# A change to a kernel

A Trainium2 kernel in raw Bass. Each change is traced through the code before it is run; then its result is given, and at the end why.

## The inputs

From the reference program:

~~~python
D_MODEL = 1024
BATCH = 1
SEQ = 256
DEPTH = 1
CHUNK = 64
N_ATTN_HEADS = 8
HEAD_DIM = 64
D_ATTN = N_ATTN_HEADS * HEAD_DIM
D_LRU = D_MODEL - D_ATTN
N_LRU_BLOCKS = 8
LRU_BLOCK = D_LRU // N_LRU_BLOCKS
CONV_WIDTH = 4
LRU_C = 8.0
N_IDX_HEADS = 8
IDX_DIM = 64
TOPK_MAX = 256
Q_BLOCK = 128
NUM_BUCKETS = 32
MAX_DISTANCE = 128
D_FF = 2816
N_MOD = 9
EPS = 1e-6
SPLIT_SIZES = (D_ATTN, D_ATTN, D_ATTN, N_IDX_HEADS * IDX_DIM, IDX_DIM, N_IDX_HEADS, D_LRU, D_LRU)
D_IN = sum(SPLIT_SIZES)
DEPTH_2 = 2
HGRN_WIDTH = D_MODEL // 4
HGRN_HEADS = HGRN_WIDTH // HEAD_DIM
HGRN_KEY_DIM = HEAD_DIM
HGRN_VAL_DIM = HEAD_DIM
HGRN_KEY_WIDTH = HGRN_HEADS * HGRN_KEY_DIM
HGRN_CHUNK = 64
ATTN_WIDTH = 3 * D_MODEL // 8
ATTN_HEADS = ATTN_WIDTH // HEAD_DIM
DILATED_PAIRS = ((128, 1), (512, 4), (2048, 16))
ATTN_BLOCK = 128
MAX_DISTANCE_2 = 2048
SSM_WIDTH = D_MODEL - HGRN_WIDTH - ATTN_WIDTH
SSM_HEADS = SSM_WIDTH // HEAD_DIM
SSM_GROUPS = 2
SSM_STATE = 128
SSM_CONV = 4
def setup_inputs(seed=0):
    out = dict(first_inputs(seed))
    for name, value in second_inputs(seed + 1).items():
        if name != "x":
            out[name + "_2"] = value
    return out
def setup_inputs(seed=0):
    import zlib
    import numpy as np
    out = dict(_drawn_inputs(seed))
    spreads = {}
    factors = {'lru_conv_b': 3.131,
     'lru_b_a': 8.0,
     'lru_b_i': 8.0,
     'hgrn_norm_w_2': 8.0,
     'q_norm_w_2': 8.0,
     'k_norm_w_2': 8.0,
     'rel_bias_2': 5.023,
     'ssm_conv_b_2': 3.081,
     'ssm_d_2': 8.0,
     'ssm_norm_w_2': 3.837,
     'ffn_norm_w_2': 8.0,
     'peer_w_query_2': 3.271,
     'peer_sub_keys_2': 3.271,
     'peer_down_2': 3.576,
     'peer_up_2': 3.219}
    for name, (base, spread) in spreads.items():
        noise = np.random.default_rng([zlib.crc32(name.encode()), seed]).standard_normal(out[name].shape)
        drawn = base * np.exp(spread * noise) if base else spread * noise
        out[name] = jnp.asarray(drawn.astype(out[name].dtype))
    for name, factor in factors.items():
        out[name] = (out[name] * factor).astype(out[name].dtype)
    return out
~~~

## The kernel

This version passes the check below. Parts that the changes do not touch are left out, as marked.

~~~python
from contextlib import ExitStack
import math
import numpy as np
import concourse.bass as bass
from concourse import mybir
AF = mybir.ActivationFunctionType
ALU = mybir.AluOpType
AX = mybir.AxisListType
F32 = mybir.dt.float32
F32R = mybir.dt.float32r
U32 = mybir.dt.uint32
T = 256
# ... lines 13 to 26 left out
N_TILES = {"ffn": 3 * NFF, "mix": 33, "hyb": 36, "peer": 264}
FIRST = {}
for _s in STAGES:
    FIRST[_s] = sum(N_TILES[s.rstrip("012")] for s in STAGES[:len(FIRST)])
TILES = sum(N_TILES[s.rstrip("012")] for s in STAGES)
LOWS = {
    "ffn1": ((1, ("dve",)), (3, ("pool",)), (63, ("dve", "dve", "dve", "dve", "dve", "pool")), (66, ("dve",))),
# ... lines 34 to 40 stand in the diff
ADA_AT = {o: n for n, o in enumerate(ADA_ORDER)}
ADA_FIRST = 16
ADA_HALF = 10
ADA_SLOTS = (10, 4)
# ... lines 45 to 49 left out
BESIDE = {
# ... lines 51 to 58 left out
    "peer": (("search", tuple(range(8, 68))), ("gates", tuple(range(70, 134)))),
# ... lines 60 to 76 left out
def beside(stage):
    score = [[] for _ in range(N_TILES[kind_of(stage)])]
    for name, slots in BESIDE[stage if stage in BESIDE else kind_of(stage)]:
        for r in slots:
            score[r].append(name)
# ... lines 82 to 90 left out
def rr(ap):
    return ap.bitcast(F32R)
# ... lines 93 to 97 left out
def half(h):
    return slice(64 * (h % 2), 64 * (h % 2) + 64)
# ... lines 100 to 121 left out
    def tick(self, kind, *key, by=1):
        name = SEMAPHORE.get(kind, kind)
        self.now[name] = n = self.now.get(name, 0) + by
        assert self.value.setdefault((kind, key), n) == n, (kind, key)
        return self.sem(kind), by
# ... lines 127 to 131 left out
class Memory:
    def __init__(self, nc, ctx, cols, consts):
        self.nc, self.cols, self.consts = nc, cols, consts
        ctx.enter_context(nc.sbuf_tensor("arena", [128, COLS], F32))
# ... lines 136 to 138 left out
        self.at, self.end = 0, COLS
        self.raw = [self.get(1024) for _ in range(NRAW)]
        self.hi = [self.get(1024) for _ in range(NSPLIT)]
        self.lo = [self.get(1024) for _ in range(NSPLIT)]
# ... lines 143 to 149 stand in the diff
        self.mod = self.get(72)
        self.lb, self.sp4, self.nw = self.get(12), self.get(4), self.get(4)
        self.scales = self.get3(3, 8)
        self.work_at = self.at
# ... lines 154 to 166 left out
    def get(self, n):
        if self.hole is not None and self.at < self.hole + 2 * D and self.at + n > self.hole:
            self.at = self.hole + 2 * D
        at = self.at
        self.at += -(-n // 8) * 8
        assert self.at <= self.end, (self.at, n)
        return self.tensor(at, n)
    def get3(self, k, n):
        return self.get(k * n).rearrange("p (k n) -> p k n", k=k)
# ... lines 176 to 188 left out
    def const(self, name, con_hyb=None):
        o, n = self.consts[name]
        if o >= self.consts["_first"]:
            return con_hyb[:, o - self.consts["_first"]:o - self.consts["_first"] + n]
        return self.con[:, o:o + n]
class Place:
    pass
def ffn_memory(M, stage):
    m = Place()
    M.begin(M.work_at, COLS - 1024 * (1 + ADA_SLOTS[0 if stage == "ffn1" else 1]))
    m.hid_hi, m.hid_lo = M.get3(NFF, T), M.get3(NFF, T)
    m.row = M.get(1024)
# ... lines 201 to 226 left out
    m.row = M.get(1024)
# ... lines 228 to 246 left out
def hyb_memory(M, stage):
# ... lines 248 to 260 left out
    hi, lo = M.get3(3, T), M.get3(3, T)
# ... lines 262 to 275 left out
def peer_memory(M, stage):
    m = Place()
    m.C = M.tensor(M.work_at, 128 * T).rearrange("p (n t) -> p n t", n=128)
    hole, M.hole = M.hole, None
    M.begin(M.work_at + 128 * T)
    m.keep = M.get3(3, T)
    m.temp = M.get3(2, T)
    m.waiting = [M.get3(8, 32) for _ in range(2)]
    M.hole = hole
# ... lines 285 to 289 left out
    m.chosen = [M.get(2048).bitcast(U32) for _ in range(2)]
    m.place, m.out3 = M.get3(2, 128).bitcast(U32), M.get3(3, 128)
    assert M.at <= M.work_at + 128 * T
    M.hole = None
    M.begin(M.x_at)
    m.o1 = [M.get3(4, 128) for _ in range(2)]
# ... lines 296 to 301 left out
    M.hole = hole
    return m
PLACES = {"ffn": ffn_memory, "mix": mix_memory, "hyb": hyb_memory, "peer": peer_memory}
class Kernel:
    def __init__(self, nc, ctx, dram, tiles, cols, consts):
        self.nc, self.dram, self.tiles = nc, dram, tiles
        self.S = Signals(nc, ctx)
        self.M = Memory(nc, ctx, cols, consts)
        self.place = {s: PLACES[kind_of(s)](self.M, s) for s in STAGES}
        self.banks = [ctx.enter_context(nc.psum_tensor(f"bank{k}", [128, 512], F32))[:, :] for k in range(8)]
        self.bank = {}
class Lane:
    own = None
    def __init__(self, e, K):
        self.e, self.K, self.S, self.M = e, K, K.S, K.M
# ... lines 317 to 320 left out
    def wait_ge(self, kind, *key):
        if self.S.counting:
            return
        name, v = SEMAPHORE.get(kind, kind), self.S.value[kind, key]
        if self.met.get(name, 0) < v:
            self.met[name] = v
            self.e.wait_ge(self.S.sem(kind), v)
# ... lines 328 to 333 left out
    def after_low(self, k):
        self.wait_ge("lo_" + LOW[k], k)
    def hi(self, k):
# ... lines 337 to 358 left out
    def taken(self):
        self.i += 1
        return self.i - 1
    def used(self):
        if self.ahead_first:
            self.ahead()
            self.step()
        else:
            self.step()
            self.ahead()
    def linear(self, n=1):
        for _ in range(n):
            self.taken()
            self.used()
# ... lines 373 to 412 left out
        M, l = self.M, self.name[-1]
# ... lines 414 to 421 left out
        m, M = self.m, self.M
# ... lines 423 to 425 left out
    def gate_counts(self, n):
        return 0 if n < 64 else n - 63 if n < 126 else 64
# ... lines 428 to 453 left out
class Tensor(Lane):
    def __init__(self, e, K):
        super().__init__(e, K)
        self.free = [(b, []) for b in K.banks]
    def take(self):
        bank, freed = self.free.pop(0)
        for event in freed:
            self.wait_ge(*event)
        return bank
    def give(self, bank, *freed):
        self.free.append((bank, freed))
# ... lines 465 to 469 left out
    def weights(self, k):
        return rr(self.M.hi[k % NSPLIT]), rr(self.M.lo[k % NSPLIT])
    def transposes(self, name, src, chunks, ready, freed):
        order, n = in_turn(chunks)
        banks = [self.take() for _ in range(n)]
        for t in range(2):
            for i in order:
                self.wait_ge(*ready(t, chunks[i]))
                o = 256 * (i // n) + 128 * t
                x = self.e.transpose(banks[i % n][:, o:o + 128], src(t, chunks[i]), self.M.const("ident"))
                if t and i + n >= len(chunks):
                    x.then_inc(*self.S.tick("turned", self.s, name, i % n))
        for b in range(n):
            self.K.bank["turned", self.s, name, b] = banks[b]
            self.give(banks[b], freed([c for i, c in enumerate(chunks) if i % n == b][-1]))
    def features(self):
        M = self.M
        shifted = kind_of(self.name) in ("ffn", "mix")
        self.transposes("x", lambda t, k: M.xn[:, t, 128 * k:128 * (k + 1)], list(range(8)),
                        lambda t, k: ("xn", self.s, t, k // 4),
                        lambda k: ("feature", self.s, "x", k) if shifted else ("h_lo", self.s, "x", k))
        if self.s:
            self.ahead()
    def linear_T(self, out):
        M, k = self.M, self.taken()
        hi, lo = self.weights(k)
        self.after_low(k)
        for c in range(8):
            self.wait_ge("h_lo", self.s, "x", c)
            w = slice(128 * c, 128 * (c + 1))
            x = self.mm3(out, (hi[:, w], lo[:, w]), (rr(M.hhi[:, c]), rr(M.hlo[:, c])), c == 0, c == 7)
        x.then_inc(*self.S.tick("tile", k))
        self.used()
        return k
    def pair(self, name, freed, n=2):
        bank = self.take()
        self.K.bank[name] = bank
# ... lines 507 to 512 stand in the diff
        n = 1024 // cols
        for q in range(8 // n):
            k = self.taken()
            hi, lo = self.weights(k)
            self.after_low(k)
            for i in range(n):
                c = n * q + i
                w = slice(cols * i, cols * (i + 1))
                self.wait_ge("h_lo", self.s, "x", c)
                for t in range(2):
                    h = slice(128 * t, 128 * (t + 1))
                    x = self.mm3(banks[t][:, 0:cols], (rr(M.hhi[:, c, h]), rr(M.hlo[:, c, h])), (hi[:, w], lo[:, w]),
                                 c == 0, c == 7)
            x.then_inc(*self.S.tick("tile", k))
            self.used()
        for t in range(2):
            self.give(banks[t], freed[t])
    def contract(self, n, freed, lead=3):
        taken = [self.take() for _ in range(4)]
        banks = self.K.bank["sums", self.s] = [taken[0:2], taken[2:4]]
        def product(t, m, j, part, k):
            hi, lo, event = part
            self.wait_ge(*event)
            self.after_low(k)
            whi, wlo = self.weights(k)
            q, c = slice(128 * t, 128 * (t + 1)), slice(512 * m, 512 * (m + 1))
            return self.mm3(banks[t][m], (hi[:, q], lo[:, q]), (whi[:, c], wlo[:, c]), j == 0, j == n - 1)
        for j in range(n - lead):
            part, k = self.part(j), self.taken()
# ... lines 542 to 545 left out
            self.used()
        tail = [(self.part(n - lead + i), self.taken()) for i in range(lead)]
# ... lines 548 to 559 left out
        for t in range(2):
            for m in range(2):
                self.give(banks[t][m], (freed, self.s, t, m))
    def start(self):
        M, e = self.M, self.e
        self.wait_ge("c_in")
        self.wait_ge("c_ones")
        for m in range(2):
            bank = self.take()
# ... lines 569 to 574 left out
    def rows(self):
        M = self.M
        yield
        bank = self.take()
        self.K.bank["rows", self.s] = bank
        self.wait_ge("gate", self.s)
        self.e.transpose(bank[0:8, 0:128], M.tiny(self.name, "gate", 8), M.const("ident")).then_inc(
# ... lines 582 to 610 left out
    def attention(self, heads, q, k, ready, pause, v, v_ready):
        s, K, M = self.s, self.K, self.M
        groups, parts = score_groups(heads), turn_parts(heads)
        obanks, pending = {}, []
        def scores(g):
            t, lists = groups[g]
            n = 128 * (t + 1)
            banks = [self.take() for _ in lists]
# ... lines 619 to 655 left out
        M, m, e = self.M, self.m, self.e
# ... lines 657 to 673 left out
        bank = self.take()
# ... lines 675 to 706 left out
    def mix(self):
        M, m, e, K = self.M, self.m, self.e, self.K
# ... lines 709 to 714 left out
        bank = self.take()
# ... lines 716 to 723 left out
        for g, (t, lists) in enumerate(score_groups(8)):
# ... lines 725 to 727 left out
            banks = [self.take() for _ in range(2)]
# ... lines 729 to 752 left out
    def levels(self):
        m, e = self.m, self.e
        steps = (0, 1, 2, 4, 8, 16, 32, 64, 128)
        def product(n):
            h = steps[n]
            banks = [self.take() for _ in range(2)]
# ... lines 759 to 785 left out
    def norms(self, i):
        m = self.m
        bank = self.take()
# ... lines 789 to 791 left out
        self.e.matmul(bank, self.M.const("heads", m.con_hyb), flat(m.sq[:, 2 * i:2 * i + 2]), start=True, stop=True).then_inc(
# ... lines 793 to 797 left out
        M, m = self.M, self.m
# ... lines 799 to 832 left out
    def decays(self):
        M, m, e = self.M, self.m, self.e
        bank = self.take()
# ... lines 836 to 844 left out
        for pair in range(3):
# ... lines 846 to 848 left out
            self.wait_ge("decay_w", self.s, pair)
            for i, hh in enumerate((2 * pair, 2 * pair + 1)):
# ... lines 851 to 854 left out
                if i:
                    x.then_inc(*self.S.tick("decay0", self.s, pair))
                x = e.matmul(b1[:, 128 * i:128 * (i + 1)], wi[:, 128:256], ut, start=True, stop=True)
            x.then_inc(*self.S.tick("decay1", self.s, pair))
# ... lines 859 to 863 left out
        bank = self.take()
# ... lines 865 to 881 left out
    def ssm(self):
        M, m, e, s = self.M, self.m, self.e, self.s
# ... lines 884 to 903 left out
        for t in range(2):
# ... lines 905 to 914 left out
            self.give(bank, ("ssm_sum", s, t))
        yield
        yield
    def hyb(self, l):
        M, m, s = self.M, self.m, self.s
# ... lines 920 to 922 left out
        self.pair(("hf", s), [("hyb_sigmoid", s)])
        self.pair(("hq", s), [("hyb_q", s)])
        for i in range(3):
            self.pair(("aqk", s, i), [("qk_square", s, i)])
        self.pair(("dt_in", s), [("dt_copy", s)], 1)
        self.linear_N(("av", s), [("hyb_vh", s, 0, 0), ("hyb_vh", s, 0, 1)])
        self.linear_N(("hg", s), [("hyb_raw", s, 0), ("hyb_raw", s, 1)])
        for i in SSM_PAIRS:
            self.pair(("sx", s, i), [("hyb_xp", s, i)], 1 if i == 2 else 2)
        self.linear_N(("z", s), [("hyb_z", s, 0), ("hyb_z", s, 1)], 256)
        def part(j):
# ... lines 934 to 939 left out
            if name == "attention":
                return rr(m.att_hi[k]), rr(m.att_lo[k]), ("h_lo", s, name, k)
            return rr(M.hhi[:, k]), rr(M.hlo[:, k]), ("h_lo", s, name, k)
        self.part = part
        self.contract(8, "x_new")
    def search(self):
        M, m, e, s = self.M, self.m, self.e, self.s
        for t in range(2):
            for g in range(4):
                bank = self.take()
# ... lines 950 to 957 left out
                yield
                yield
                self.give(bank, ("keys_read", s, t, 2 * g + 1))
            bank = self.take()
            self.K.bank["table", s, t] = bank
            e.matmul(bank[:, 0:256], M.const("ident"), M.const("iota")[:, 0:16].unsqueeze(1).to_broadcast([128, 16, 16]),
                     start=True, stop=True).then_inc(*self.S.tick("table", s, t))
            self.give(bank, ("chosen", s, t, 1))
            for _ in range(17):
                yield
            bank = self.take()
            self.K.bank["found", s, t] = bank
            self.wait_ge("found", s, t, 2)
            for j in range(3):
                x = e.transpose(bank[:, 128 * j:128 * (j + 1)], m.out3[:, j], M.const("ident"))
            x.then_inc(*self.S.tick("found_turned", s, t))
            self.give(bank, ("kept", s, t))
            yield
    def gate_product(self, g):
        m = self.m
        bank = self.take()
        self.K.bank["gates", self.s, g] = bank
        self.wait_ge("one_hot1", self.s, g)
        for j in range(4):
            x = self.e.matmul(bank[:, 128 * j:128 * (j + 1)], m.o2[g % 2][:, j], m.o1[g % 2][:, j], start=True, stop=True)
# ... lines 983 to 993 stand in the diff
        for i in range(4):
            self.pair(("pq", s, i), [("peer_q", s, i)])
        self.tasks = {"search": self.search(), "gates": self.gates()}
# ... lines 997 to 1003 stand in the diff
        self.part = lambda j: (rr(m.his[peer_ring(j // 4)][:, j % 4]), rr(m.los[peer_ring(j // 4)][:, j % 4]),
                               ("up_lo", s, j // 4))
        self.contract(128, "x_new")
def peer_ring(n):
    return 0 if n == 0 else 1 + (n - 1) % 2
class Scalar(Lane):
    own = "act_own"
    def hi(self, k):
        M = self.M
# ... lines 1013 to 1015 left out
        self.e.activation(rr(M.hi[k % NSPLIT]), M.raw[k % NRAW], AF.Copy).then_inc(*self.S.tick("hi", k))
    def start(self):
        M = self.M
# ... lines 1019 to 1022 left out
        M, n = self.M, self.n_ada
# ... lines 1024 to 1029 left out
    def squares(self, s, t, halves=(0, 1)):
        M = self.M
        ss = self.norm_of(s, f"x_ss{t}", 2)
        for m in halves:
            c = slice(512 * m, 512 * (m + 1))
# ... lines 1035 to 1041 left out
    def shifted(self, k):
        M, s = self.M, self.s
# ... lines 1044 to 1046 left out
        if k >= 4:
            self.wait_ge("h_lo", s, "x", k - 4)
# ... lines 1049 to 1053 left out
    def plain(self, name, chunks):
        s, hi = self.s, self.split_dest(name)[0]
        n = -(-len(chunks) // 2)
        for i, k in enumerate(chunks):
            self.wait_ge("turned", s, name, i % n)
            if i >= n:
                self.wait_ge("h_lo", s, name, chunks[i - n])
# ... lines 1061 to 1081 left out
    def rows(self):
        yield
        self.wait_ge("gate_turned", self.s)
        self.e.activation(self.m.row[0:8, 0:128], self.K.bank["rows", self.s][0:8, 0:128], AF.Copy).then_inc(
# ... lines 1086 to 1113 left out
        M, e = self.M, self.e
# ... lines 1115 to 1143 left out
    def hidden_part(self, j):
        m, s = self.m, self.s
        self.wait_ge("hidden", s, j)
        self.e.activation(rr(m.hid_hi[:, j]), m.hd[j % 3], AF.Copy).then_inc(*self.S.tick("hidden_hi", s, j))
# ... lines 1148 to 1173 left out
        m, s, M, K = self.m, self.s, self.M, self.K
# ... lines 1175 to 1190 left out
    def recurrence(self):
        M, m, e = self.M, self.m, self.e
# ... lines 1193 to 1216 left out
        e.activation(m.th, m.a2, AF.Ln, bias=M.const("tiny")).then_inc(*self.mark())
# ... lines 1218 to 1229 left out
        e.activation(rs, self.K.bank["lru_norm"][:, 0:256], AF.Ln, scale=1.0 / 512, bias=M.const("eps")).then_inc(
# ... lines 1231 to 1234 left out
        for c in range(4):
            self.wait_ge("lru_scaled", c)
            e.activation(rr(m.rec_hi[:, c]), m.xc[:, c], AF.Copy).then_inc(*self.S.tick("lru_hi", c))
# ... lines 1238 to 1261 left out
    def two(self, dst, event, k, func=AF.Copy, **kw):
        self.linear(2)
        self.wait_ge("tile", self.i - 1)
        self.e.activation(dst, self.K.bank[k].rearrange("p (c t) -> p c t", c=2), func, **kw).then_inc(*self.S.tick(*event))
    def recurrent(self, i):
        M, m, e, bank = self.M, self.m, self.e, self.K.bank["xl", i]
# ... lines 1268 to 1274 left out
    def mix(self):
        M, m, e, K, dram = self.M, self.m, self.e, self.K, self.K.dram
# ... lines 1277 to 1286 left out
        bank = K.bank["ki",]
# ... lines 1288 to 1304 left out
        for i in range(4):
            dst = (m.qT, m.kT)[i // 2]
# ... lines 1307 to 1341 left out
    def norms(self, i):
# ... lines 1343 to 1345 left out
        self.e.activation(rs, self.K.bank["norm", s, i], AF.Ln, scale=1.0 / 64, bias=self.M.const("eps")).then_inc(
# ... lines 1347 to 1372 left out
    def decays(self):
        M, m, e, s = self.M, self.m, self.e, self.s
# ... lines 1375 to 1384 left out
        for pair in range(3):
            b0, b1 = self.K.bank["decay", s, pair]
            h2 = slice(2 * pair, 2 * pair + 2)
            self.wait_ge("decay0", s, pair)
            e.activation(flat(m.eb0[:, h2]), b0, AF.Exp).then_inc(*self.S.tick("decay_exp", s, pair, 0))
            self.wait_ge("decay1", s, pair)
            e.activation(flat(m.eb1[:, h2]), b1[:, 0:256], AF.Exp).then_inc(*self.S.tick("decay_exp", s, pair, 1))
# ... lines 1392 to 1411 left out
        M, m, s, e = self.M, self.m, self.s, self.e
# ... lines 1413 to 1427 left out
    def hyb(self, l):
        M, m, e, K, s, dram = self.M, self.m, self.e, self.K, self.s, self.K.dram
# ... lines 1430 to 1442 left out
        e.activation(flat(m.lf), flat(m.fg), AF.Ln, bias=M.const("tiny")).then_inc(*self.S.tick("hyb_lf", s))
# ... lines 1444 to 1463 left out
        for i in SSM_PAIRS:
            n = 1 if i == 2 else 2
            self.linear(n)
# ... lines 1467 to 1473 left out
        self.linear(2)
# ... lines 1475 to 1486 left out
    def search(self):
        m, s = self.m, self.s
        for t in range(2):
# ... lines 1490 to 1497 left out
            self.e.activation(m.keep[:, :, 128 * t:128 * (t + 1)],
# ... lines 1499 to 1513 left out
        for g in range(61, 64):
            store(g)
    def put(self, n):
        m, s, e = self.m, self.s, self.e
# ... lines 1518 to 1526 stand in the diff
            x = e.activation(dst[:, :, some:], src[:, :, some:], AF.Gelu_apprx_tanh)
        if some > done:
            b = done // 32
            if b >= 2:
                self.wait_ge("block", s, b - 2)
# ... lines 1532 to 1540 stand in the diff
        self.wait_ge("block", s, 7)
        self.wait_ge("gelu_put", s, 126 if n else 124)
        if n in (1, 2):
            self.after_tile(135)
        if n > 2:
            self.after_tile(136 + 4 * (n - 2) + 3)
        self.e.activation(rr(flat(m.his[peer_ring(n)])), flat(m.C[:, 4 * n:4 * n + 4]), AF.Copy).then_inc(
            *self.S.tick("up_hi", s, n))
    def peer(self, l):
        M, m, e, K, s, dram = self.M, self.m, self.e, self.K, self.s, self.K.dram
# ... lines 1551 to 1556 left out
        for n in range(0, 128, 2):
            if n == 62:
                self.ahead_first = False
            self.linear(2)
            self.put(n)
# ... lines 1562 to 1576 left out
class Vector(Lane):
    own = "dve_own"
    def low(self, k):
        M = self.M
        if LOW[k] == "dve":
            self.wait_ge("hi", k)
            self.e.tensor_tensor(rr(M.lo[k % NSPLIT]), M.raw[k % NRAW], M.hi[k % NSPLIT], ALU.subtract).then_inc(
# ... lines 1584 to 1587 left out
        M, n = self.M, self.n_ada
# ... lines 1589 to 1601 left out
        M = self.M
# ... lines 1603 to 1617 left out
        M = self.M
# ... lines 1619 to 1627 left out
    def shifted(self):
        M, s, f = self.M, self.s, self.m.f
        copied = []
        def rest(k):
            self.settle(copied[k])
            self.e.tensor_tensor(rr(M.hlo[:, k]), f[k % 4], M.hhi[:, k], ALU.subtract).then_inc(*self.S.tick("h_lo", s, "x", k))
        for k in range(8):
# ... lines 1635 to 1637 left out
            self.e.tensor_copy(rr(M.hhi[:, k]), f[k % 4]).then_inc(*self.mark())
# ... lines 1639 to 1657 left out
    def plain(self, name, chunks):
        s = self.s
        hi, lo = self.split_dest(name)
        n = -(-len(chunks) // 2)
        for i, k in enumerate(chunks):
            src, column = self.turned_chunk(name, i, n), self.column(name, k)
# ... lines 1664 to 1668 left out
            x.then_inc(*self.S.tick("h_lo", s, name, k))
# ... lines 1670 to 1676 left out
        M, j = self.M, SHIFT[self.name] + 2
# ... lines 1678 to 1685 left out
    def gated_residual(self):
        M, m, s, e = self.M, self.m, self.s, self.e
        def times(t, h):
            self.wait_ge("square", s, "y", t, h)
            self.wait_ge("row_in", s)
            e.tensor_tensor(m.tmp[:, t, h], self.K.bank["sums", s][t][h], m.row[:, 512 * h:512 * (h + 1)], ALU.mult).then_inc(
# ... lines 1692 to 1715 left out
        M, s = self.M, self.s
# ... lines 1717 to 1735 left out
        M, e = self.M, self.e
# ... lines 1737 to 1747 left out
        e.tensor_scalar(M.sp4, l4, 4.0, None, op0=ALU.mult).then_inc(*self.mark())
# ... lines 1749 to 1790 left out
    def hidden_part(self, j):
        m, s = self.m, self.s
        self.wait_ge("hidden_hi", s, j)
        self.e.tensor_tensor(rr(m.hid_lo[:, j]), m.hd[j % 3], m.hid_hi[:, j], ALU.subtract).then_inc(*self.S.tick("hidden_lo", s, j))
# ... lines 1795 to 1819 left out
    def attention(self, heads, bias):
        m, s, M, K, e = self.m, self.s, self.M, self.K, self.e
# ... lines 1822 to 1830 left out
        def attended(t, out):
# ... lines 1832 to 1836 left out
            e.tensor_tensor(out.rearrange("p (h d) -> p h d", h=heads),
                            K.bank["attended", s, t][:, 0:64 * heads].rearrange("p (h d) -> p h d", h=heads),
                            inv.unsqueeze(2).to_broadcast([128, heads, 64]), ALU.mult).then_inc(
                *self.S.tick("attended", s, t))
        return biased, attended
    def select(self):
        M, m, e = self.M, self.m, self.e
# ... lines 1844 to 1854 left out
        for t in range(2):
# ... lines 1856 to 1861 left out
            for h in (0, 3):
                e.tensor_tensor(m.bm[t][:, h:h + 3], m.bias[:, h:h + 3, 256 - n:256],
                                m.score[t].unsqueeze(1).to_broadcast([128, 3, n]), ALU.add).then_inc(*self.mark())
                self.selected = self.n_own
                yield
    def recurrence(self):
        M, m, e = self.M, self.m, self.e
        v8, m8 = M.tiny("mix1", "v8", 4), M.tiny("mix1", "m8", 4)
        self.settle(self.sp4_done)
        e.tensor_scalar(v8, M.sp4, 2.0, None, op0=ALU.mult)
# ... lines 1872 to 1916 left out
        for c in range(4):
            self.wait_ge("lru_hi", c)
            e.tensor_tensor(rr(m.rec_lo[:, c]), m.xc[:, c], m.rec_hi[:, c], ALU.subtract).then_inc(*self.S.tick("lru_lo", c))
        yield
    def mix_attention(self):
        M, m, s, e = self.M, self.m, self.s, self.e
# ... lines 1923 to 1927 left out
        def done(t):
# ... lines 1929 to 1947 left out
    def mix(self):
        M, m, e, K = self.M, self.m, self.e, self.K
# ... lines 1950 to 1957 left out
        for g, (t, lists) in enumerate(score_groups(8)):
# ... lines 1959 to 1961 left out
            for u in range(2):
                self.wait_ge("index_relu", g, u)
                for i, h in enumerate(lists[u]):
                    if h:
                        self.wait_ge(*done)
# ... lines 1967 to 1969 left out
                    done = "index_sum", g, u, i
# ... lines 1971 to 1978 left out
    def levels(self):
        M, m, e, s, K = self.M, self.m, self.e, self.s, self.K
# ... lines 1981 to 1983 left out
        for c in range(2):
            e.tensor_tensor_scan(m.b64[:, c], M.const("reset64", m.con_hyb), m.lf[:, c], 0.0, ALU.mult, ALU.add).then_inc(
                *self.mark())
        for c in range(2):
            e.tensor_tensor_scan(m.b128[:, c], M.const("reset128", m.con_hyb), m.lf[:, c], 0.0, ALU.mult, ALU.add).then_inc(
                *self.mark())
        scanned = self.n_own
        def put(n):
            h = steps[n]
            self.wait_ge("level", s, n)
            for u in range(2):
                bank, A = K.bank["level", s, n][u], m.A[u][:, 0:512]
                if h == 0:
                    x = e.tensor_tensor(A.rearrange("p (g t) -> p g t", g=4), bank.rearrange("p (g t) -> p g t", g=4),
                                        M.const("ident").unsqueeze(1).to_broadcast([128, 4, 128]), ALU.mult)
                else:
                    mask = M.const(f"level{h}", m.con_hyb).bitcast(U32).rearrange("p (n j) -> p n j", j=h)
                    self.wait_ge("level_put", s, n - 1, u)
                    x = e.copy_predicated(A.rearrange("p (g n u j) -> p g n u j", g=4, u=2, j=h)[:, :, :, 1],
                                          mask.unsqueeze(1).to_broadcast([128, 4, 64 // h, h]),
                                          bank[:, 0:256].rearrange("p (g n j) -> p g n j", g=4, j=h))
                x.then_inc(*self.S.tick("level_put", s, n, u))
# ... lines 2006 to 2042 left out
        M, m, s, l = self.M, self.m, self.s, int(self.name[-1])
# ... lines 2044 to 2074 left out
    def decays(self):
        M, m, e, s, l = self.M, self.m, self.e, self.s, self.name[-1]
# ... lines 2077 to 2080 left out
        e.tensor_tensor(d3, self.K.bank["dt", s][:, 0:64].rearrange("p (t h) -> p t h", t=2)[:, :, 0:6],
                        M.col("dt_bias" + l, 0, 6).unsqueeze(1).to_broadcast([128, 2, 6]), ALU.add).then_inc(
# ... lines 2083 to 2093 left out
        for pair in range(3):
# ... lines 2095 to 2101 left out
            x.then_inc(*self.S.tick("decay_w", s, pair))
            yield
        yield
    def hgrn(self):
        M, m, e, s = self.M, self.m, self.e, self.s
# ... lines 2107 to 2110 left out
        e.tensor_reduce(ss, sq, AX.X, ALU.add).then_inc(*self.mark())
# ... lines 2112 to 2119 left out
        M, m, e, s, l = self.M, self.m, self.e, self.s, self.name[-1]
# ... lines 2121 to 2130 left out
    def ssm(self):
        M, m, e, s, K = self.M, self.m, self.e, self.s, self.K
        dtv = M.tiny(self.name, "dtv", 12)
        for g in range(2):
            bank = K.bank["bc", s, g]
            self.wait_ge("bc", s, g)
            e.tensor_tensor(m.bc0[:, g], bank[:, 0:256], M.const("upto_ones"), ALU.mult).then_inc(*self.S.tick("bc_put", s, g, 0))
            e.tensor_tensor(m.bc1[:, g], bank[:, 256:384], M.const("upto"), ALU.mult).then_inc(*self.S.tick("bc_put", s, g, 1))
# ... lines 2139 to 2169 left out
        M, m, s = self.M, self.m, self.s
# ... lines 2171 to 2194 left out
        bank = self.K.bank["keys", s, t, g]
# ... lines 2196 to 2216 left out
    def search(self):
        M, m, e, s = self.M, self.m, self.e, self.s
        e8, r8 = M.tiny(self.name, "e8", 8), M.tiny(self.name, "r8", 8)
        for t in range(2):
# ... lines 2221 to 2228 left out
            e.tensor_tensor(m.cand.rearrange("p (h a b) -> p h a b", h=8, a=16),
                            s4[:, :, 0].unsqueeze(3).to_broadcast([128, 8, 16, 16]),
                            s4[:, :, 1].unsqueeze(2).to_broadcast([128, 8, 16, 16]), ALU.add).then_inc(*self.mark())
# ... lines 2232 to 2265 left out
            for c in range(2):
                self.settle()
                e.tensor_tensor(m.chosen[c].rearrange("p (h k a) -> p h k a", h=8, a=16),
                                t4[:, :, c].unsqueeze(2).to_broadcast([128, 8, 16, 16]),
                                m.place[:, c].rearrange("p (h k) -> p h k", h=8).unsqueeze(3).to_broadcast([128, 8, 16, 16]),
                                ALU.bitwise_xor).then_inc(*self.S.tick("chosen", s, t, c))
                yield
                self.wait_ge("chosen", s, t, c)
                e.tensor_reduce(m.out3[:, 1 + c], m.chosen[c].rearrange("p (k a) -> p k a", a=16), AX.X, ALU.min).then_inc(
# ... lines 2275 to 2279 left out
            e.tensor_tensor(g3, tv3, tv3[:, :, 0:1].to_broadcast([128, 8, 16]), ALU.subtract).then_inc(*self.S.tick("best", s, t))
# ... lines 2281 to 2283 left out
            e.tensor_reduce(e8, g3, AX.X, ALU.add).then_inc(*self.mark())
            self.settle()
            e.reciprocal(r8, e8).then_inc(*self.mark())
            self.settle()
            e.tensor_tensor(g3, g3, r8.unsqueeze(2).to_broadcast([128, 8, 16]), ALU.mult).then_inc(*self.S.tick("found", s, t, 2))
            yield
            yield
# ... lines 2291 to 2297 stand in the diff
            self.wait_ge("x_saved", s)
            if g >= 2:
                self.wait_ge("gates", s, g - 2)
            e.tensor_tensor(o2, iota, m.keep[:, 2, 4 * g:4 * g + 4].unsqueeze(2).to_broadcast(wide), ALU.is_equal).then_inc(
# ... lines 2302 to 2308 stand in the diff
            b = g // 8
            k = 64 + 8 * b
            bank = self.K.bank["gates", s, g].rearrange("p (t n) -> p n t", t=4)
            c = m.C[:, :, 4 * g:4 * g + 4]
            self.wait_ge("gates_copy", s, g)
            self.wait_ge("gelu", s, k - 2)
            e.tensor_tensor(c[:, 0:k], bank[:, 0:k], c[:, 0:k], ALU.mult).then_inc(*self.S.tick("gates_put", s, g))
            if g % 8 == 7:
                n = 126 if b == 7 else k + 8
                c = m.C[:, k:n, 32 * b:32 * b + 32]
                self.wait_ge("gelu", s, n - 2)
                e.tensor_tensor(c, m.waiting[b % 2][:, 0:n - k], c, ALU.mult).then_inc(*self.S.tick("block", s, b))
        for i in range(64):
            if i >= 3:
                store(i - 3)
            one_hots(i)
# ... lines 2325 to 2337 stand in the diff
        self.e.tensor_tensor(rr(flat(m.los[i])), flat(m.C[:, 4 * n:4 * n + 4]), flat(m.his[i]), ALU.subtract).then_inc(
            *self.S.tick("up_lo", s, n))
    def peer(self, l):
        self.features()
        self.linear(8)
        self.tasks = {"search": self.search(), "gates": self.gates()}
# ... lines 2344 to 2351 stand in the diff
                self.up(0)
        self.up(1)
        def part(j):
            if j and j % 4 == 0 and j // 4 + 1 < 32:
# ... lines 2356 to 2359 left out
class Gpsimd(Lane):
    own = "pool_own"
    def low(self, k):
        M = self.M
        if LOW[k] == "pool":
            self.wait_ge("hi", k)
            self.e.tensor_tensor(rr(M.lo[k % NSPLIT]), M.raw[k % NRAW], M.hi[k % NSPLIT], ALU.subtract).then_inc(
                *self.S.tick("lo_pool", k))
    def start(self):
        M, e, dram = self.M, self.e, self.K.dram
# ... lines 2370 to 2373 left out
        M, n = self.M, self.n_ada
# ... lines 2375 to 2381 left out
    def rstd(self, r, v, n, *key):
        half = self.M.const("minus_half")
        self.wait_ge("mean", *key)
        self.e.tensor_tensor(r, v, half if n == 1 else half.to_broadcast([128, n]), ALU.pow).then_inc(*self.S.tick("rstd", *key))
# ... lines 2386 to 2400 left out
        M, s = self.M, self.s
# ... lines 2402 to 2457 left out
        M = self.M
# ... lines 2459 to 2486 left out
        M = self.M
# ... lines 2488 to 2498 left out
        M, m, s = self.M, self.m, self.s
# ... lines 2500 to 2522 left out
    def peer(self, l):
# ... lines 2524 to 2533 left out
class Sync(Lane):
# ... lines 2535 to 2564 left out
    def rows(self):
# ... lines 2566 to 2570 left out
        self.e.dma_start(line, m.row[0:8, 0:128]).then_inc(*self.S.tick("row_out", s, by=16))
        yield
        self.wait_ge("row_out", s)
        self.e.dma_start(m.row, bass.AP(line.tensor, line.offset, [[0, 128], [1, D]])).then_inc(
# ... lines 2575 to 2590 left out
    def peer(self, l):
# ... lines 2592 to 2605 left out
        K = Kernel(nc, ctx, dram, tiles, cols, consts)
# ... lines 2607 to 2665 left out
def constants():
# ... lines 2667 to 2669 left out
    def const(name, v):
        v = np.broadcast_to(np.asarray(v, np.float32), (128, np.shape(v)[1]))
        where[name] = (where["_n"], v.shape[1])
        where["_n"] += v.shape[1]
        parts.append(v)
# ... lines 2675 to 2710 left out
def prepare(inputs):
# ... lines 2712 to 2732 left out
    for l in range(2):
        w = a["w_in_2"][l]
        hq, hf, hi, hg, aq, ak, av, sz, sx, sd = np.split(
# ... lines 2736 to 2750 left out
    def put(name, v):
        cols[name] = cols["_n"]
        cols["_n"] += v.shape[1]
        parts.append(v)
    def column(name, v):
        put(name, v.reshape(-1, 128).T)
    def row(name, v):
# ... lines 2758 to 2795 left out
~~~

## The check

Each version is built for the chip and then run in the instruction-level simulator with its race detector on. The run must end, and the outputs must be finite and agree with the reference within bounds. A version can fail by a data race, a semaphore race, a deadlock, NaN or inf, wrong values, a read of memory that it has not written, or a refusal by the build. The simulator fills memory that was never written with NaN and refuses most reads of bytes that still belong to an earlier tile.

## Change 1, to the kernel above

~~~diff
--- before.py
+++ after.py
@@ -34,7 +34,7 @@
     "mix1": ((33, ("dve",)),),
     "ffn2": ((3, ("dve",)), (63, ("dve", "dve", "dve", "dve", "dve", "pool")), (66, ("dve",))),
     "hyb": ((1, ("dve",)), (3, ("pool",)), (36, ("dve",))),
-    "peer": ((1, ("dve",)), (3, ("pool",)), (11, ("dve", "pool")), (73, ("pool", "pool", "pool", "dve")), (137, ("dve",)),
+    "peer": ((1, ("dve",)), (3, ("pool",)), (11, ("dve", "pool")), (73, ("pool", "pool", "pool", "dve")), (137, ("pool",)),
              (261, ("dve", "pool")), (264, ("dve",))),
 }
 ADA_ORDER = [8 * j + k for k in range(8) for j in (1, 0)] + list(range(16, 72))
@@ -143,7 +143,8 @@
         self.x_at = self.at
         self.x = self.get3(2, D)
         self.fixed_h = self.at
-        self.hhi, self.hlo = self.get3(8, T), self.get3(8, T)
+        self.h = self.get(16 * T).rearrange("p (u c t) -> p u c t", u=2, c=8)
+        self.hhi, self.hlo = self.h[:, 0], self.h[:, 1]
         self.par = self.get(cols["_n"])
         self.con = self.get(consts["_first"])
         self.smalls = [self.get(NSMALL) for _ in range(2)]
@@ -507,6 +508,26 @@
         for i in range(n):
             self.linear_T(bank[:, 256 * i:256 * (i + 1)])
         self.give(bank, *freed)
+    def linear_wide(self, bank):
+        M, e, k = self.M, self.e, self.taken()
+        hi, lo = self.weights(k)
+        self.after_low(k)
+        for c in range(8):
+            self.wait_ge("h_lo", self.s, "x", c)
+            w = slice(128 * c, 128 * (c + 1))
+            e.matmul(bank, hi[:, w], rr(M.h[:, :, c]), start=(c == 0), stop=False)
+            x = e.matmul(bank[:, 0:256], lo[:, w], rr(M.hhi[:, c]), start=False, stop=(c == 7))
+        x.then_inc(*self.S.tick("tile", k))
+        self.used()
+    def down(self, n):
+        s, banks = self.s, []
+        for i in range(2):
+            bank = self.take()
+            self.K.bank["down", s, n + i] = bank
+            banks.append(bank)
+            self.linear_wide(bank)
+        self.give(banks[0], ("gelu_put", s, n) if self.gate_counts(n) >= 8 else ("down_sum", s, n))
+        self.give(banks[1], ("down_sum", s, n + 1))
     def linear_N(self, name, freed, cols=512):
         M, banks = self.M, [self.take() for _ in range(2)]
         self.K.bank[name] = banks
@@ -983,11 +1004,16 @@
         x.then_inc(*self.S.tick("gates", self.s, g))
         self.give(bank, ("gates_put", self.s, g))
     def gates(self):
+        bank = self.take()
+        self.K.bank["iota", self.s] = bank
+        self.e.matmul(bank[:, 0:128], self.M.const("ident"), self.M.const("iota"), start=True, stop=True).then_inc(
+            *self.S.tick("iota", self.s))
         for g in range(64):
             if g:
                 self.gate_product(g - 1)
             yield
         self.gate_product(63)
+        self.give(bank, ("one_hot1", self.s, 63))
     def peer(self, l):
         M, m, s = self.M, self.m, self.s
         self.features()
@@ -997,7 +1023,7 @@
         for n in range(0, 128, 2):
             if n == 62:
                 self.ahead_first = False
-            self.pair(("down", s, n), [("gelu", s, n)])
+            self.down(n)
             if n == 124:
                 self.ahead_first = True
                 next(self.tasks["gates"], None)
@@ -1518,9 +1544,9 @@
         groups = self.gate_counts(n)
         done = 32 * (groups // 8)
         some = done + 32 if groups % 8 else done
-        src = self.K.bank["down", s, n].rearrange("p (n t) -> p n t", n=2)
+        src, gated = m.temp, self.K.bank["down", s, n].rearrange("p (n t) -> p n t", n=2)
         dst = m.C[:, n:n + 2]
-        self.wait_ge("tile", self.i - 1)
+        self.wait_ge("down_sum", s, n + 1)
         if some < T:
             if n >= 64:
                 self.wait_ge("kept", s, 1)
@@ -1532,9 +1558,7 @@
             k = n - (64 + 8 * b)
             x = e.activation(m.waiting[b % 2][:, k:k + 2], src[:, :, done:some], AF.Gelu_apprx_tanh)
         if done:
-            if n > 72:
-                self.wait_ge("gelu_put", s, n - 2)
-            x = e.activation(m.temp[:, :, 0:done], src[:, :, 0:done], AF.Gelu_apprx_tanh)
+            x = e.activation(gated[:, :, 0:done], src[:, :, 0:done], AF.Gelu_apprx_tanh)
         x.then_inc(*self.S.tick("gelu", s, n))
     def up(self, n):
         m, s = self.m, self.s
@@ -2291,7 +2315,9 @@
             yield
     def gates(self):
         M, m, e, s = self.M, self.m, self.e, self.s
-        iota, wide = M.const("iota").unsqueeze(1).to_broadcast([128, 4, 128]), [128, 4, 128]
+        self.wait_ge("iota", s)
+        row = self.K.bank["iota", s][:, 0:128]
+        iota, wide = row.unsqueeze(1).to_broadcast([128, 4, 128]), [128, 4, 128]
         def one_hots(g):
             o1, o2 = m.o1[g % 2], m.o2[g % 2]
             self.wait_ge("kept", s, 1)
@@ -2302,7 +2328,7 @@
                 *self.S.tick("one_hot2", s, g))
             for j in range(4):
                 t = 4 * g + j
-                x = e.tensor_scalar(o1[:, j], M.const("iota"), m.keep[:, 1, t:t + 1], m.keep[:, 0, t:t + 1], op0=ALU.is_equal,
+                x = e.tensor_scalar(o1[:, j], row, m.keep[:, 1, t:t + 1], m.keep[:, 0, t:t + 1], op0=ALU.is_equal,
                                     op1=ALU.mult)
             x.then_inc(*self.S.tick("one_hot1", s, g))
         def store(g):
@@ -2325,13 +2351,22 @@
             yield
         for g in range(61, 64):
             store(g)
+    def add_halves(self, n):
+        m, s = self.m, self.s
+        if n:
+            self.wait_ge("gelu", s, n - 2)
+        for i in range(2):
+            self.wait_ge("tile", self.i - 2 + i)
+            self.e.tensor_reduce(m.temp[:, i], self.K.bank["down", s, n + i].rearrange("p (u t) -> p t u", u=2), AX.X, ALU.add).then_inc(
+                *self.S.tick("down_sum", s, n + i))
     def put(self, n):
         m, s = self.m, self.s
         done = 32 * (self.gate_counts(n) // 8)
         if done:
             dst = m.C[:, n:n + 2, 0:done]
             self.wait_ge("gelu", s, n)
-            self.e.tensor_tensor(dst, m.temp[:, :, 0:done], dst, ALU.mult).then_inc(*self.S.tick("gelu_put", s, n))
+            src = self.K.bank["down", s, n].rearrange("p (n t) -> p n t", n=2)[:, :, 0:done]
+            self.e.tensor_tensor(dst, src, dst, ALU.mult).then_inc(*self.S.tick("gelu_put", s, n))
     def up(self, n):
         m, s, i = self.m, self.s, peer_ring(n)
         self.wait_ge("up_hi", s, n)
@@ -2344,8 +2379,13 @@
         for n in range(0, 128, 2):
             if n == 62:
                 self.ahead_first = False
-            self.linear(2)
-            self.put(n)
+            self.linear()
+            if n and n <= 124:
+                self.put(n - 2)
+            self.linear()
+            self.add_halves(n)
+            if n >= 124:
+                self.put(n)
             if n == 124:
                 self.ahead_first = True
                 next(self.tasks["gates"], None)
~~~

### Trace

1. Diff, in order.
- LOWS["peer"]: low parts of tiles 73 to 136 move from dve to pool.
- Memory: `self.h` is 16*T = 4096 columns in one piece; `hhi` and `hlo` become its halves.
- Tensor `linear_wide`: one bank per tile. A 512-column product `hi x (hhi|hlo)`, then `lo x hhi` added on columns 0:256.
- Tensor `down(n)`: two banks per n instead of one, freed by `down_sum`, or by `gelu_put` for the first when gated.
- Tensor `gates`: an "iota" bank is held until gate product 63.
- Tensor `peer`: `pair` becomes `down`.
- Scalar `put`: source is `m.temp`, gated output goes to bank `down, n`, and the wait becomes `down_sum, n+1`. The `gelu_put, n-2` wait is removed.
- Vector `gates`: iota is read from PSUM after the wait on "iota".
- Vector `add_halves`: reduces each bank into `m.temp[:, i]`. `put` reads the gated bank.
- Vector `peer`: `linear`, `put(n-2)`, `linear`, `add_halves(n)`, with `put(n)` added for n >= 124.

2. Layout of `h`. Two gets of 2048 columns become one of 4096, so later addresses stay the same. `M.h[:, :, c]` is [128, 2, 256] with outer step 2048, 512 moving columns, and the output fills one 2 KiB bank. The partition step is untouched.

3. Arithmetic of `linear_wide`. At c = 0, `start` clears the bank's bits and writes 512 columns. Then `lo x hhi` finds the bits set on 0:256 and adds. For c = 1..7 both halves accumulate. Columns 256:512 never see stop=True, but the Trainium skill's PSUM page says `last_mm` behaves as 0x0, so nothing is lost on the chip. The sum of the two halves is the old three-product sum.

4. `add_halves`. After two `linear()` calls `self.i - 2 + i` names the two tiles of this n. The reduce has one PSUM input, fp32, with an SBUF output of 256 columns: legal. Write-after-read on `m.temp`: `wait_ge("gelu", s, n - 2)` covers all the Scalar reads of n-2, since the tick sits on the last activation. At n = 0 the write comes earlier than the old first use of temp (n = 72). It follows tile 8, which follows the stage's feature transposes on Tensor. Other owners of those columns are in left-out lines.

5. Gated part, n = 72: gate_counts = 9, done = 32, some = 64. Scalar writes columns of bank `down, 72` after `down_sum, 73`, which follows both reduces on Vector. Vector's `put(72)` waits `gelu, 72`, and the bank is freed by `gelu_put, 72`. At n = 70 the count is 7, done is 0 and the bank is freed by `down_sum`; the conditions agree. n = 124 and 126: `put(122)` runs in trip 124 between tiles, then `put(124)`, and `put(126)` last. Trip 126 skips `put(124)` through `n <= 124`, so each n is put once.

6. Iota bank. Tensor's first gates step is at slot 70, inside n = 62, and Vector's is at slot 70 too. Ident times iota gives exact small integers. The o1 and o2 operations take one PSUM tensor input each. The bank returns after product 63, before `contract` takes four. Seven remaining banks cover two downs and one gate product.

7. Bank rotation during the search. Banks are a FIFO of eight, and `take` waits on the events of the popped bank. Before, a pair took one bank for two tiles; now each tile takes one. Do events that arrive late still arrive in time? The late one is `self.give(bank, ("chosen", s, t, 1))` on the "table" bank, given at once and followed by 17 yields.

8. Slots by hand, t = 0. Search steps start at slot 8, one per slot. Four key groups with two yields each use slots 8 to 15. At slot 16 (n = 8, first tile) the down bank A is out. The last key bank is given back, table is taken and given: the free list holds seven, table last. Takes afterwards: tile 17 is first, 18 second, 19 third, 20 fourth, 21 fifth, 22 sixth, 23 seventh. Hence Tensor must wait for `chosen, s, 0, 1` before the first matmul of tile 23. In the old code the takes fell at 18, 20, ..., 30, so the same bank came up at slot 30.

9. Where does Vector stand? Trip n = 14 holds tiles 22 and 23. Vector runs the step of slot 22, the step of slot 23, then `add_halves(14)`, which waits on tile 22 and then `wait_ge("tile", ...)` for tile 23. It gets past only if tile 23 is done. So `chosen, s, 0, 1` must be issued by Vector's step at slot 23, that is by its step offset 15. The old Vector loop had only `linear(2)` and `put(n)`, with no tile wait of its own for small n.

10. Which offset does `chosen, 0, 1` have? Lines 2232 to 2265 are left out, so the exact yields cannot be counted. The printed frame bounds it indirectly. Tensor's t-cycle is 8 + 17 + 1 = 26 steps, with the wait on `found, s, t, 2` at offset 25. Vector ends its own cycle with the `found` tick and three yields, which fits `found` at offset 23 in a matching cycle. Between `chosen` for c = 1 and `found` stand one printed yield, a reduce, eight omitted lines, the best subtraction, a sum, a reciprocal and a product. That puts `chosen, 0, 1` near offset 20 to 22, slots 28 to 30. The key reads alone occupy about eight steps, and ranking 256 candidates for eight heads follows before the c loop. Offset 15 would leave at most about six yields for that ranking and make the 17-yield spacing pointless.

11. The cycle: Tensor tile 23 waits for Vector's `chosen, 0, 1`; Vector, whose `add_halves(14)` waits for tile 23, cannot issue it before. Scalar's `put(14)` waits for `down_sum, 15`. Nothing else issues the tick, since `chosen` comes from Vector in program order.

12. Remaining places. The key banks free on `keys_read, 2g+1` within about two slots, so eight-slot rotation suffices. The found bank frees on `kept`, issued by Scalar in lines left out; the same faster rotation bears on it. The low parts moved to pool only need `hi(k)`.

13. Weighing. Arithmetic, temp ordering and the gated bank hold on the printed lines. The new per-tile bank consumption joined with Vector's new wait on every tile closes a cycle around tile 23, provided `chosen` comes after step offset 15, which the 26-step frame strongly suggests but omitted yields leave unproved. It would be met before any gate work. The forecast is a hang.

Verdict before the run: it deadlocks (chance of passing: 27 in 100).

### Result

The version deadlocked.

~~~text
DeadlockException: Deadlock detected!
simulate(): machine quiescent with 26 timeline(s) still parked — deadlock:
  core 0 I-17336: parked on SemWait { wait: SyncWait { sync_type: semaphore, id: 193, ant_name: Some("chosen"), wait_mode: sem_ge_imm, wait_value: Some(2), wait_reg: None }, receive_overhead_ns: 12 }
  core 0 I-2227: parked on SemWait { wait: SyncWait { sync_type: semaphore, id: 125, ant_name: Some("hi"), wait_mode: sem_ge_imm, wait_value: Some(233), wait_reg: None }, receive_overhead_ns: 35 }
  core 0 I-4311: parked on SemWait { wait: SyncWait { sync_type: semaphore, id: 102, ant_name: Some("tile"), wait_mode: sem_ge_imm, wait_value: Some(229), wait_reg: None }, receive_overhead_ns: 8 }
[cut]
~~~

## Trying a fix

Step 11 names the cycle: `chosen` 2 is `chosen, s, 0, 1`, on which the take waits; `tile` 229 is Scalar in `hi`, probably later than tile 23; `hi` 233 is backlog; the message is cut. The table bank must leave rotation until its readers are past.

~~~diff
--- before.py
+++ after.py
@@ -984,7 +984,7 @@
             e.matmul(bank[:, 0:256], M.const("ident"), M.const("iota")[:, 0:16].unsqueeze(1).to_broadcast([128, 16, 16]),
                      start=True, stop=True).then_inc(*self.S.tick("table", s, t))
-            self.give(bank, ("chosen", s, t, 1))
             for _ in range(17):
                 yield
+            self.give(bank, ("chosen", s, t, 1))
             bank = self.take()
             self.K.bank["found", s, t] = bank
~~~

The table bank now stays out for the 17 yields, so no tile take meets `chosen`. Seven banks rotate, enough for two down banks freed by `down_sum`. The bank returns just before the found bank is taken, at the same total. The found bank still waits for `kept`, after fewer slots than before, and the gate phase, with its held iota bank and regular reuse, has not yet run. Those are the remaining risks; on the printed lines they seem to fit. Chance of passing: 77 in 100.

The patched version passed the check.

The run confirms that holding the table bank ends the cycle; the patched version was not run on a chip. It cures the fault and costs one bank less in rotation over the 17 yields. Two claims go too far: "must leave rotation", and "no tile take meets `chosen`", since a later take still waits on it, already satisfied. The found bank's early give on `kept` has the same shape.

## Why change 1 failed

The rule comes from the code: no wait may depend on an instruction that is queued behind a wait for something that can only come after the first wait. A bank given early passes its event to whichever take comes up. Before the change one take per pair put the table bank likely at tile 34, and the printed Vector loop had no tile wait of its own here. A chip would hang too.

The trace in hindsight. Steps 7 to 11 decided it, and the table bank's part in the cause is right. The tile numbers are false, likely through a yield hidden in left-out lines: 60 slots (8 to 67) make two cycles of 30, not step 10's "8 + 17 + 1 = 26 steps", which is also step 13's "26-step frame". The message agrees: if the stages before this one are two ffn, one mix and one hyb (`STAGES` is left out), they take 66 + 33 + 66 + 36 = 201 tiles, and `tile` 229 is this stage's tile 27, counted from 0. On that count step 8's "use slots 8 to 15" should be 8 to 19, and its "first matmul of tile 23" should be tile 27; "the same bank came up at slot 30" should be 34. Step 9's "`add_halves(14)`" should be 18, step 11's "Tensor tile 23" tile 27. "Offset 15" in steps 9, 10 and 13 should be 19. What was derived from these moves too: step 8's "At slot 16 (n = 8, first tile)" is slot 20 (n = 12), its takes fall at tiles 21 to 27 and, in the old code, at 22 to 34; step 9's trip is n = 18 with tiles 26 and 27; step 10's wait on `found` is at offset 29 and its key reads take twelve steps; step 11's `put(14)` and `down_sum, 15` are `put(18)` and `down_sum, 19`; and step 13's "tile 23" is tile 27. Step 10's place for `chosen` was a guess; the result settles only that Vector had not issued it by the wait at which it parked. Step 12's worry about the found bank did not come true: the patched version passed with that bank still given at once.

To carry over. When a change takes PSUM banks faster from a first-in, first-out list and adds waits on another engine, recount at which tile each bank given early comes up, and whether its freeing event can be issued before that tile.
